# A change to a kernel

A Trainium2 kernel in raw Bass. Each change is traced through the code before it is run; then its result is given, and at the end why.

## The inputs

From the reference program:

~~~python
D_MODEL = 1024
BATCH = 1
SEQ = 512
DEPTH = 1
DEC_BATCH = 8
DEC_SEQ = 1
PAST_LEN = 4096
PAGE_SIZE = 128
D_RNN = D_MODEL
RG_BLOCKS = 8
RG_BW = D_RNN // RG_BLOCKS
CONV_W = 4
RG_C = 8.0
M_HEADS = 4
M_DK = D_MODEL // M_HEADS
M_DV = D_MODEL // M_HEADS
D_M = M_HEADS * M_DV
MLSTM_CHUNK = 128
D_FF = ((8 * D_MODEL // 3) + 255) // 256 * 256
N_MOD = 9
N_IN = D_RNN + 2 * M_HEADS * M_DK + 2 * D_M + 2 * M_HEADS + 2 * D_MODEL
EPS = 1e-6
kernel_name = 'griffin_mlstm_macaron_adaln_step'
~~~

The reference program's inputs, by name, type and shape:

~~~text
x_prompt: float32 [1, 512, 1024]
x_sample: float32 [8, 1, 1024]
state_conv: float32 [1, 8, 3, 1024]
state_rg_h: float32 [1, 8, 1024]
state_C: float32 [1, 8, 4, 256, 256]
state_n: float32 [1, 8, 4, 256]
state_m: float32 [1, 8, 4]
c_prompt: float32 [1, 1024]
c_sample: float32 [8, 1024]
w_ada: float32 [1, 1024, 9216]
b_ada: float32 [1, 9216]
g_norm1: float32 [1, 1024]
w_ff1_in: float32 [1, 1024, 5632]
w_ff1_out: float32 [1, 2816, 1024]
g_norm2: float32 [1, 1024]
w_in: float32 [1, 1024, 7176]
conv_w: float32 [1, 4, 1024]
conv_b: float32 [1, 1024]
w_rg_a: float32 [1, 8, 128, 128]
b_rg_a: float32 [1, 1024]
w_rg_i: float32 [1, 8, 128, 128]
b_rg_i: float32 [1, 1024]
rg_lambda: float32 [1, 1024]
b_ig: float32 [1, 4]
b_fg: float32 [1, 4]
w_br_a: float32 [1, 1024, 1024]
w_br_b: float32 [1, 1024, 1024]
w_out: float32 [1, 1024, 1024]
g_norm3: float32 [1, 1024]
w_ff2_in: float32 [1, 1024, 5632]
w_ff2_out: float32 [1, 2816, 1024]
g_final: float32 [1024]
~~~

## The kernel

This version passes the check below. Parts that the changes do not touch are left out, as marked.

~~~python
from contextlib import ExitStack
import numpy as np
import concourse.bass as bass
from concourse import mybir
from concourse.alu_op_type import AluOpType as ALU
F32 = mybir.dt.float32
F32R = mybir.dt.float32r
ACT = mybir.ActivationFunctionType
P = 128
D = 1024
KT = D // P
NP_ = 512
NB = 8
T = NP_ + NB
HALF = T // 2
D_FF = 2816
FT = D_FF // P
# ... lines 18 to 21 left out
CONV_W = 4
# ... lines 23 to 28 left out
LEAD = 2
BANKS = 4
# ... lines 31 to 41 left out
(SH1, SC1, GA1, SH2, SC2, GA2, SH3, SC3, GA3) = range(NMOD)
(V_G1, V_G2, V_G3, V_GF, V_CB, V_BA, V_BI, V_LAM, NVEC) = range(9)
RG_BUFS = 4
MIX = [("gates", 0)]
# ... lines 46 to 50 left out
EARLY = 4
# ... lines 52 to 65 left out
NMIX = len(MIX)
FIRST_OF = {what: min(i for i, key in enumerate(MIX) if key[0] == what) for what, _ in MIX}
C_FFI1 = 0
C_FFO1 = C_FFI1 + len(UP1) * UP1_LOOPS
C_MIX = C_FFO1 + 3 * KT
C_FFI2 = C_MIX + NMIX
# ... lines 72 to 75 left out
T_MIX = T_FFO1 + KT
T_FFI2 = T_MIX + NMIX
T_FFO2 = T_FFI2 + 2 * FT
T_OF = {key: T_MIX + i for i, key in enumerate(MIX)}
# ... lines 80 to 115 left out
M_NORM2 = M_ADA1 + UP1_LOOPS * BANKS
M_MIX = M_NORM2 + 3
JOB = {}
# ... lines 119 to 121 left out
M_NORM3 = M_MIX + len(JOB)
# ... lines 123 to 125 left out
S_XN2 = S_HID1 + FT
S_HA = S_XN2 + 2 + KT
S_HB = S_HA + KT
S_MG = S_HB + KT
S_XN3 = S_MG + KT
# ... lines 131 to 134 left out
ZW = T + NB + 1 + 3
ZH = ZW // 2
PRE = 2
def computed(m):
    return m + 1 - BANKS + NORM1_JOBS - len(MOD_GROUPS) * UP1_LOOPS * (m >= M_NORM2)
# ... lines 140 to 142 left out
def build(nc, xT, cT, w_ada, b_ada, ff1_in, ff1_out, w_mix, ff2_in, ff2_out, vecs, conv_w, w_rg,
# ... lines 144 to 146 left out
    with ctx:
        def sb(name, shape, dt=F32, stack=ctx):
            return stack.enter_context(nc.sbuf_tensor(name, shape, dt))
        def sem(name):
            return ctx.enter_context(nc.semaphore(name))
# ... lines 152 to 166 left out
        stc = sb("stc", [P, KT, CONV_W - 1, NB])
        sth = sb("sth", [P, KT, NB])
# ... lines 169 to 171 left out
        gain = sb("gain", [P, KT, NB + 1])
        vec = sb("vec", [P, NVEC, KT])
        cw = sb("cw", [P, KT, CONV_W])
        gb_t = sb("gb_t", [P, 1])
# ... lines 176 to 182 stand in the diff
        maskneg = sb("maskneg", [P, P])
        tb = [sb(f"tb{i}", [P, T]) for i in range(4)]
        ssq = sb("ssq", [P, T])
        ys = sb("ys", [P, KT, NB])
        tmp8 = sb("tmp8", [P, NB])
        aT = sb("aT", [P, CH, HEADS])
        stn = sb("stn", [P, HEADS, DT, NB])
        stm = sb("stm", [HEADS, NB])
# ... lines 191 to 197 stand in the diff
        arow = sb("arow", [P, 2, 4 * P], F32, pro_stack)
# ... lines 199 to 201 left out
        ma = sb("ma", [P, KT, T], F32, mix_stack)
# ... lines 203 to 209 left out
        k_0 = sb("k_0", [P, DT, T], F32, heads_stack)
# ... lines 211 to 223 stand in the diff
        mg_l = sb("mg_l", [P, KT, T], F32R, mg_stack)
# ... lines 225 to 241 left out
        n_cs, n_ho = KT * (CONV_W - 1) * NB, KT * (NB + 1)
# ... lines 243 to 249 stand in the diff
        def two(ap):
            return ap.rearrange("p (h n) -> p h n", h=2)
        def slot_view(t):
            return big[t % 2][:, :, 0:HALF]
# ... lines 254 to 257 left out
        chunk_done = sem("chunk_done")
        evac = [sem(f"evac{i}") for i in range(2)]
        job_done = sem("job_done")
        taken = [sem(f"taken{i}") for i in range(BANKS)]
        src_ready = sem("src_ready")
        hi_ready = sem("hi_ready")
        lo_ready = sem("lo_ready")
# ... lines 265 to 274 left out
        z_shift_hi = sem("z_shift_hi")
# ... lines 276 to 281 stand in the diff
        cs32_ready = sem("cs32_ready")
# ... lines 283 to 291 left out
        nrm_ready = sem("nrm_ready")
        root_ready = sem("root_ready")
        gain_ready = sem("gain_ready")
        rg_in = sem("rg_in")
        conv_done = sem("conv_done")
        conv_kept = sem("conv_kept")
        rg_ra = sem("rg_ra")
        rg_w = sem("rg_w")
        rg_sq = sem("rg_sq")
        exp_sp = sem("exp_sp")
        sp_abs = sem("sp_abs")
# ... lines 303 to 321 left out
        y_out = [sem(f"y_out{i}") for i in range(4)]
# ... lines 323 to 328 stand in the diff
            eng.wait_ge(taken[m % BANKS], m // BANKS + 1)
# ... lines 330 to 381 left out
        def _(pool):
# ... lines 383 to 393 left out
            nc.gpsimd.memset(eps_t[:, :], EPS).then_inc(const_ready, 1)
            pool.wait_ge(const_ready, 2)
            nc.gpsimd.tensor_tensor(sel2[:, :], ident[:, 0:NB], ident[:, 32:32 + NB], ALU.add).then_inc(const_ready, 1)
            nc.gpsimd.memset(qk_rows[:, :].bitcast(F32), 0.0).then_inc(const_ready, 1)
            nc.gpsimd.memset(fm_rows[:, :, :].bitcast(F32), 0.0).then_inc(const_ready, 1)
            pool.dma_start(cw[:, :, :], conv_w).then_inc(rg_in, 16)
# ... lines 400 to 409 stand in the diff
                pool.dma_start(cst_c[:, n % STATES, :, :], st_C[n].rearrange("p (d e) -> p d e", d=DT)
                               ).then_inc(c_in[n % STATES], 16)
            def store_state(n):
                wait_taken(pool, JOB["kq", n // NB, n % NB])
                pool.dma_start(o_Cs[n].rearrange("p (d e) -> p d e", d=DT), cst_c[:, n % STATES, :, :]
# ... lines 415 to 427 stand in the diff
            pool.dma_start(o_h, hout[:, :, :]).then_inc(state_out, 16)
# ... lines 429 to 436 left out
                    pool.dma_start(o_Cp[h, dt], cst[:, dt, :]).then_inc(cp_out, 16)
# ... lines 438 to 443 stand in the diff
                pool.wait_ge(c_out[i], 16 * len(range(i, HEADS * NB, STATES)))
        @block.tensor
        def _(pe):
            def product(c, c_expr, t, t_half, xh, xl, k0, n, first=True, last=True, ready=None):
                pe.wait_ge(w_lo_ready, c_expr + 1)
                if first and not (isinstance(t_half, int) and t_half == 0):
                    pe.wait_ge(evac[t % 2], t_half)
# ... lines 451 to 483 left out
            def unnormalised(index, c0, t0, m, ssq_count):
                def part(n, kts):
                    t = t0 + n
                    wh, wl = w_h[(c0 + n) % RING], w_l[(c0 + n) % RING]
                    if kts[0] == 0:
                        pe.wait_ge(w_lo_ready, c0 + n + 1)
                        pe.wait_ge(evac[t % 2], t // 2)
                    for kt in kts:
                        pe.wait_ge(z_lo, KT * (index - 1) + kt + 1)
                        w = slice(kt * P, (kt + 1) * P)
                        for s, (a, b) in enumerate(((wh, xn_h), (wh, xn_l), (wl, xn_h))):
                            for hf in range(2):
                                ins = nc.tensor.matmul(big[t % 2][:, hf, 0:ZH], a[:, w],
                                                       b[:, kt, hf * ZH:(hf + 1) * ZH],
                                                       start=kt == 0 and s == 0, stop=kt == KT - 1 and s == 2)
                        if kt == KT - 1:
                            ins.then_inc(chunk_done, 1)
# ... lines 501 to 513 stand in the diff
                for c in range(CH + 1):
                    t0 = min(c * P, T - P)
                    ins = nc.tensor.matmul(b[:, c:c + 1], ssq[:, t0:t0 + P], ones[:, 0:1], start=True, stop=True)
                ins.then_inc(job_done, 1)
            def norm_spread(index, m):
                prompt, samples = job(m + 1), job(m + 2)
                pe.wait_ge(root_ready, index + 1)
# ... lines 521 to 750 left out
        def _(act):
            A = nc.scalar.activation
            own = [0]
            def link(ins):
                own[0] += 1
                ins.then_inc(ach, 1)
                act.wait_ge(ach, own[0])
            def split(c, c_expr, need, width=KT * P, urgent=False):
                act.wait_ge(raw_in[c % RING], need)
                if not isinstance(c_expr, int) or c_expr >= RING:
                    act.wait_ge(chunk_done, c_expr - (RING - 1))
                from_ = 0
                if urgent:
                    from_ = width // 2
                    A(w_h[c % RING][:, 0:from_], raw[:, c % RING, 0:from_], ACT.Copy).then_inc(first_half, 1)
                A(w_h[c % RING][:, from_:width], raw[:, c % RING, from_:width], ACT.Copy).then_inc(w_hi_ready, 1)
            def arrivals(c):
                return 16 * (c // RING + 1)
# ... lines 769 to 775 left out
            def root(m):
                act.wait_ge(job_done, computed(m))
                A(rroot[:, :], bank[m % BANKS][:, 0:CH + 1], ACT.Sqrt, bias=eps_t[:, :],
                  scale=1.0 / D).then_inc(taken[m % BANKS], 1)
            def raw_high(index, kt, shift):
                act.wait_ge(gain_ready, index)
                if kt == 0:
                    A(xn_h[:, :, T:T + NB + 1], mod[:, shift * KT:(shift + 1) * KT, :], ACT.Copy).then_inc(z_shift_hi, 1)
# ... lines 784 to 802 stand in the diff
                def samples(kts):
# ... lines 804 to 822 stand in the diff
                    act.wait_ge(job_done, turned)
                A(out[0:NR, 0:n * P], bank[m % BANKS][0:NR, 0:n * P], ACT.Copy).then_inc(taken[m % BANKS], 1)
            def ffn(cb, tbase, pattern, loops, s_hid, sq_base, x_base):
# ... lines 826 to 844 left out
                def up(i, pattern):
                    A(warm[:, :], eps_t[0:1, :], ACT.Silu)
                    for k, kind in enumerate(pattern):
                        step(k, cb + k, tbase + PRE * (tbase != T_FFI1) + pattern[:k].count("P"), i, kind,
                             k + 1 < len(pattern))
                        for g, (t0, n) in enumerate(MOD_GROUPS):
                            if kind == "M" and pattern[:k + 1].count("M") == t0 + n:
                                take_rows(M_ADA1 + g, i * len(pattern) + (cb + k + 1), tb[2 + g], n,
                                          i * len(MOD_GROUPS) + computed(M_ADA1 - 1))
                first = 1 if tbase == T_FFI1 else 0
# ... lines 855 to 862 stand in the diff
                cb += loops * len(pattern)
                co = cb
                def turn(i):
                    for jj in range(2):
                        for k in range(3):
                            c = co + 3 * jj + k + LEAD
# ... lines 869 to 874 stand in the diff
                            raw_high(1, i * 2 + jj, SH2)
# ... lines 876 to 881 stand in the diff
                    turn(KT // 2 - 1)
# ... lines 883 to 886 left out
            A(cs[:, :, :], cs[:, :, :], ACT.Silu).then_inc(cs_ready, 1)
# ... lines 888 to 906 left out
            def first_high(g):
# ... lines 908 to 910 left out
                for kt in (2 * g, 2 * g + 1):
# ... lines 912 to 915 left out
                    A(xn_h[:, kt, 0:NP_], tb[kt % 4][:, 0:NP_], ACT.Identity,
                      bias=mod[:, 2 * kt + 1, 0:1]).then_inc(hi_ready, 1)
# ... lines 918 to 928 left out
            split(C_FFI1 + 2, C_FFI1 + 2, arrivals(C_FFI1 + 2))
            first_high(3)
            first_take(4)
# ... lines 932 to 959 stand in the diff
                        for hf in range(2):
# ... lines 961 to 966 stand in the diff
                    wait_taken(act, JOB["rga", j, 1])
                    A(rg_a[p][:, :], rg_r[p][:, :], ACT.Exp, scale=c8[:, 0, j:j + 1]).then_inc(rg_ra, 1)
                    act.wait_ge(rg_ra, 2 * j + 1)
                    A(rg_r[p][:, :], rg_r[p][:, :], ACT.Tanh, scale=c8[:, 1, j:j + 1]).then_inc(rg_ra, 1)
                for j in pair:
                    act.wait_ge(rg_w, j + 1)
                    A(rg_v[j % 2][:, :], rg_v[j % 2][:, :], ACT.Sqrt).then_inc(rg_sq, 1)
            def small_job(key):
# ... lines 975 to 1002 left out
                elif kind == "qk":
                    act.wait_ge(job_done, computed(m))
                    A(qk_rows[0:NB, :], src[0:NB, :], ACT.Copy).then_inc(qk_hi, 1)
                elif kind == "kq":
# ... lines 1007 to 1010 left out
                    A(cst_c[:, n % STATES, :, :], cst_c[:, n % STATES, :, :], ACT.Identity,
# ... lines 1012 to 1018 stand in the diff
                src = slot_view(t)
                e = evac[t % 2]
                if i < PRE:
                    pass
# ... lines 1023 to 1029 stand in the diff
                      bias=vec[:, V_CB, j:j + 1]).then_inc(e, 1)
                elif what in "qkv":
                    h, dt = divmod(j, DT)
                    if what == "v":
                        dst = v_t
                        if h == 0:
                            act.wait_ge(lo_ready, S_HA + KT)
# ... lines 1037 to 1039 left out
                    A(two(dst[:, dt, :]), src, ACT.Copy).then_inc(e, 1)
                elif what == "gb" and j < EARLY:
                    A(two(sgb[j]), src, ACT.Sigmoid).then_inc(e, 1)
                elif what == "ga":
                    if j < 2:
# ... lines 1045 to 1051 stand in the diff
                        act.wait_ge(src_ready, sources(S_HB) + j)
                    else:
                        wait_evac(act, T_OF["brb", j - 1])
                    A(two(tb[0 if what != "o" else 2][:, :]), src, ACT.Sigmoid).then_inc(e, 1)
                for jj in RG_SCAN.get(i, ()):
                    high(S_HA + jj, hb_h[:, jj, :], rg_u[jj % RG_BUFS])
                if what == "o":
                    high(S_HB + j, hb_h[:, j, :], hm[:, j % DT, :])
# ... lines 1060 to 1065 stand in the diff
                if i == F_EXP_AT:
                    act.wait_ge(f_abs, 1)
                    A(tb[3][0:HEADS, :], tb[3][0:HEADS, :], ACT.Exp, scale=-1.0).then_inc(f_exp, 1)
                elif i == ROW_EXP_AT:
                    act.wait_ge(row_arg, 1)
# ... lines 1071 to 1082 stand in the diff
        @block.vector
        def _(dve):
            V = nc.vector
            own = [0]
            def link(ins):
                own[0] += 1
                ins.then_inc(dch, 1)
                dve.wait_ge(dch, own[0])
            def split(c, c_expr, width=KT * P, urgent=None):
                from_ = 0
                if urgent is not None:
                    from_ = width // 2
                    dve.wait_ge(first_half, urgent)
                    V.tensor_tensor(w_l[c % RING][:, 0:from_], raw[:, c % RING, 0:from_],
                                    w_h[c % RING][:, 0:from_], ALU.subtract)
                dve.wait_ge(w_hi_ready, c_expr + 1)
                V.tensor_tensor(w_l[c % RING][:, from_:width], raw[:, c % RING, from_:width],
                                w_h[c % RING][:, from_:width], ALU.subtract).then_inc(w_lo_ready, 1)
            def low(s, out, src, hi):
                dve.wait_ge(hi_ready, s + 1)
                V.tensor_tensor(out, src, hi, ALU.subtract).then_inc(lo_ready, 1)
# ... lines 1104 to 1124 left out
            def inverse_root(m):
                wait_taken(dve, m)
                V.reciprocal(rroot[:, :], rroot[:, :]).then_inc(root_ready, 1)
                return bank[(m + 1) % BANKS][:, 0:NP_], bank[(m + 2) % BANKS][:, 0:NB]
            def raw_low(index, kt, shift):
                V.tensor_tensor(ys[:, kt, :], x[:, kt, NP_:T], gain[:, kt, 1:], ALU.mult).then_inc(z_rows, 1)
                if kt == 0:
                    dve.wait_ge(z_shift_hi, index)
                    V.tensor_tensor(xn_l[:, :, T:T + NB + 1], mod[:, shift * KT:(shift + 1) * KT, :],
                                    xn_h[:, :, T:T + NB + 1], ALU.subtract)
                dve.wait_ge(z_hi, KT * (index - 1) + kt + 1)
# ... lines 1136 to 1173 stand in the diff
                link(V.tensor_tensor(ys[:, :, :], ys[:, :, :], rs8[:, :].unsqueeze(1).broadcast_to([P, KT, NB]),
# ... lines 1175 to 1182 stand in the diff
                for kt in range(KT):
                    dve.wait_ge(hi_ready, s_base + LOW_AT[kt] + 1)
                    V.scalar_tensor_tensor(xn_l[:, kt, 0:NP_], tb[kt % 4][:, 0:NP_],
                                           mod[:, shift * KT + kt, 0:1], xn_h[:, kt, 0:NP_],
                                           ALU.add, ALU.subtract).then_inc(lo_ready, 1)
                    if kt == 2:
# ... lines 1189 to 1200 stand in the diff
                V.scalar_tensor_tensor(x[:, kt, 0:HALF], big_t[:, 0, 0:HALF], mod[:, gate, 0:1],
                                       x[:, kt, 0:HALF], ALU.mult, ALU.add)
                V.scalar_tensor_tensor(x[:, kt, HALF:NP_], big_t[:, 1, 0:NP_ - HALF], mod[:, gate, 0:1],
                                       x[:, kt, HALF:NP_], ALU.mult, ALU.add)
                V.tensor_tensor(tmp8[:, :], big_t[:, 1, NP_ - HALF:HALF], mod[:, gate, 1:],
                                ALU.mult).then_inc(evac[t % 2], 1)
                dve.wait_ge(evac[t % 2], ready_count)
                V.tensor_tensor(x[:, kt, NP_:T], x[:, kt, NP_:T], tmp8[:, :], ALU.add).then_inc(x_ready, 1)
            def ffn(cb, tbase, pattern, loops, s_hid, gate, sq_base):
# ... lines 1210 to 1242 left out
                if first:
# ... lines 1244 to 1253 stand in the diff
                if "M" in pattern:
# ... lines 1255 to 1266 left out
                def turn(i):
                    for jj in range(2):
# ... lines 1269 to 1273 left out
                        dve.wait_ge(chunk_done, i * 6 + (co + 3 * jj + 3))
                        add_gated(to + jj, i * 2 + jj, i * 2 + (jj + gate), i + ((to + jj) // 2 + 1))
                        add_squares(i * 2 + (sq_base + jj), False)
                        if tbase == T_FFI1:
# ... lines 1278 to 1283 stand in the diff
                        turn(i)
                    turn(KT // 2 - 1)
            def log1p_times2z(z, z2, p):
                link(V.tensor_tensor(z2, z, z, ALU.mult))
                link(V.tensor_scalar(p, z2, 1.0 / 19, None, ALU.mult))
                for n in range(17, 1, -2):
# ... lines 1290 to 1295 stand in the diff
                first, n = ADA_GROUPS[g]
# ... lines 1297 to 1310 left out
            def first_norm(g):
                pair = slice(2 * g, 2 * g + 2)
# ... lines 1313 to 1317 left out
                def prompt(kt):
                    if kt >= 4:
                        dve.wait_ge(lo_ready, S_XN1 + 3 * ((kt - 4) // 2) + 2 + kt % 2)
                    ins = V.scalar_tensor_tensor(tb[kt % 4][:, 0:NP_], x[:, kt, 0:NP_], gain[:, kt, 0:1],
                                                 bank[B_RSTD][:, 0:NP_], ALU.mult, ALU.mult)
                    ins.then_inc(nrm_ready if kt < KT - 1 else taken[B_RSTD], 1)
# ... lines 1324 to 1360 left out
            first_norm(3)
# ... lines 1362 to 1395 stand in the diff
                    if w < NC - 1:
                        link(ins)
# ... lines 1398 to 1418 stand in the diff
            def gate_rows(stage):
                f, ig, m = row_f[:, :], row_i[:, :], row_m[:, :]
# ... lines 1421 to 1427 stand in the diff
                    link(V.tensor_scalar(t1, t3, 2.0, None, ALU.add))
                    link(V.reciprocal(t1, t1))
# ... lines 1430 to 1482 left out
            def small_job(key):
# ... lines 1484 to 1549 left out
                elif kind == "kq":
                    done()
                    sample_state(h, b, src, free)
                    if b == NB - 1:
# ... lines 1554 to 1560 stand in the diff
                    rg_scan(jj)
                    rg_low(jj)
                if what == "xrg":
                    conv(j)
                elif what == "bra":
                    dve.wait_ge(chunk_done, C_MIX + i + 1)
                    wait_evac(dve, T_OF["ga", j])
                    V.tensor_tensor(two(ma[:, j, :]), two(ma[:, j, :]), slot_view(t), ALU.mult).then_inc(evac[t % 2], 1)
                elif what == "brb":
# ... lines 1570 to 1575 left out
                    gate = sgb[j] if j < EARLY else tb[0][:, :]
# ... lines 1577 to 1593 left out
                for key in AFTER[i]:
# ... lines 1595 to 1601 stand in the diff
            dve.wait_ge(job_done, computed(M_NORM4 + 2))
# ... lines 1603 to 1631 left out
    gates = np.zeros((D, P), f32)
# ... lines 1633 to 1699 left out
~~~

## The check

Each version is built for the chip and then run in the instruction-level simulator with its race detector on. The run must end, and the outputs must be finite and agree with the reference within bounds. A version can fail by a data race, a semaphore race, a deadlock, NaN or inf, wrong values, a read of memory that it has not written, or a refusal by the build. The simulator fills memory that was never written with NaN and refuses most reads of bytes that still belong to an earlier tile.

## Change 1, to the kernel above

~~~diff
--- before.py
+++ after.py
@@ -176,7 +176,10 @@
         warm = sb("warm", [1, 1])
         rroot = sb("rroot", [P, CH + 1])
         eps_t = sb("eps_t", [P, 1])
-        zsh = sb("zsh", [P, 3])
+        sp = sb("sp", [P, 4, KT])
+        c8 = sb("c8", [P, 2, KT])
+        stc_sum = sb("stc_sum", [P, KT, NB])
+        stc_term = sb("stc_term", [P, KT, NB])
         rs8 = sb("rs8", [P, NB])
         ident = sb("ident", [P, P])
         ones = sb("ones", [P, P])
@@ -191,7 +194,7 @@
         hid_stack = ExitStack()
         hid_h = sb("hid_h", [P, FT, T], F32R, hid_stack)
         hid_l = sb("hid_l", [P, FT, T], F32R, hid_stack)
-        zt = sb("zt", [P, 3, T], F32, hid_stack)
+        z_up = sb("z_up", [P, 2 * ZW + NP_], F32, hid_stack)
         hid_stack.close()
         pro_stack = ExitStack()
         adaw = sb("adaw", [P, ADA_FIRST, KT * P], F32, pro_stack)
@@ -211,13 +214,13 @@
         rg_stack = ExitStack()
         ma_flat = ma[:, :, :].rearrange("p k t -> p (k t)")
         n_x = CONV_W - 1 + T
+        z_mix = ma_flat[:, 2 * (T + n_x):2 * (T + n_x + ZW) + NP_]
         rg_u = [sb(f"rg_u{i}", [P, T], F32, rg_stack)[:, :] for i in range(2)]
         rg_u += [ma[:, i, :] for i in range(2)]
         rg_x = [sb(f"rg_x{i}", [P, n_x], F32, rg_stack)[:, :] for i in range(2)]
         rg_x += [ma_flat[:, 2 * T + i * n_x:2 * T + (i + 1) * n_x] for i in range(2)]
         rg_r, rg_i, rg_a, rg_v = ([sb(f"rg_{n}{i}", [P, T], F32, rg_stack) for i in range(2)] for n in "riav")
         wrg = sb("wrg", [P, 2, KT, P], F32, rg_stack)
-        c8 = sb("c8", [P, 2, KT], F32, rg_stack)
         rg_stack.close()
         mg_stack = ExitStack()
         mg_h = sb("mg_h", [P, KT, T], F32R, mg_stack)
@@ -243,7 +246,6 @@
         convs = ssq[:, 0:n_cs].rearrange("p (k j b) -> p k j b", k=KT, j=CONV_W - 1)
         hout = ssq[:, n_cs:n_cs + n_ho].rearrange("p (k n) -> p k n", k=KT)
         convp = ssq[:, n_cs + n_ho:n_cs + n_ho + KT * (CONV_W - 1)].rearrange("p (k j) -> p k j", k=KT)
-        sp = ssq[:, T - 4 * KT:T].rearrange("p (a k) -> p a k", a=4)
         cst = tb[1][:, 0:DT * (HD + 1)].rearrange("p (d e) -> p d e", d=DT)
         big = [ctx.enter_context(nc.psum_tensor(f"big{i}", [P, 2, 512], F32)) for i in range(2)]
         bank = [ctx.enter_context(nc.psum_tensor(f"bank{i}", [P, 512], F32)) for i in range(BANKS)]
@@ -276,6 +278,9 @@
         z_lo = sem("z_lo")
         z_free = sem("z_free")
         z_scaled = sem("z_scaled")
+        z_samples = sem("z_samples")
+        z_taken = sem("z_taken")
+        stc_part = sem("stc_part")
         z_gate = sem("z_gate")
         z_pair = sem("z_pair")
         cs_zero = sem("cs_zero")
@@ -323,6 +328,10 @@
         dch = sem("dch")
         ach = sem("ach")
         block = ctx.enter_context(nc.Block())
+        def z_tile(flat, n):
+            return flat[:, n * ZW:(n + 1) * ZW]
+        def z_root(flat):
+            return flat[:, 2 * ZW:2 * ZW + NP_]
         def wait_evac(eng, t):
             eng.wait_ge(evac[t % 2], t // 2 + 1)
         def wait_taken(eng, m):
@@ -400,10 +409,21 @@
             pool.dma_start(gb_t[:, :], gate_b).then_inc(rg_in, 16)
             pool.dma_start(stn[:, :, :, :], st_n).then_inc(rg_in, 16)
             pool.dma_start(stm[:, :], st_m).then_inc(rg_in, 16)
+            pool.wait_ge(chunk_done, C_FFO1)
+            pool.dma_start(stc[:, :, :, :], st_conv).then_inc(rg_in, 16)
+            pool.dma_start(sth[:, :, :], st_h).then_inc(rg_in, 16)
+            pool.wait_ge(rg_in, 16 * 6)
+            def stc_tap(out, w):
+                nc.gpsimd.tensor_tensor(out[:, :, :], stc[:, :, w, :], cw[:, :, w].unsqueeze(2).broadcast_to([P, KT, NB]),
+                                        ALU.mult).then_inc(stc_part, 1)
+            stc_tap(stc_sum, 0)
+            for w in range(1, CONV_W - 1):
+                stc_tap(stc_term, w)
+                pool.wait_ge(stc_part, 2 * w)
+                nc.gpsimd.tensor_tensor(stc_sum[:, :, :], stc_sum[:, :, :], stc_term[:, :, :], ALU.add).then_inc(stc_part, 1)
+                pool.wait_ge(stc_part, 2 * w + 1)
             pool.wait_ge(chunk_done, C_MIX)
             pool.dma_start(wrg[:, :, :, :], w_rg).then_inc(rg_in, 16)
-            pool.dma_start(stc[:, :, :, :], st_conv).then_inc(rg_in, 16)
-            pool.dma_start(sth[:, :, :], st_h).then_inc(rg_in, 16)
             def load_state(n):
                 if n >= STATES:
                     pool.wait_ge(c_out[n % STATES], 16 * (n // STATES))
@@ -415,13 +435,33 @@
                                ).then_inc(c_out[n % STATES], 16)
             for n in range(STATES):
                 load_state(n)
+            def scaled(index, n, t0, m, flat):
+                rows = z_tile(flat, n)
+                wait_evac(pool, t0 + n)
+                if n == 0:
+                    wait_taken(pool, m + 1)
+                    wait_taken(pool, m + 2)
+                    if index == 1:
+                        pool.wait_ge(rg_in, 16 * 7)
+                        nc.gpsimd.tensor_tensor(rows[:, T:T + 1], rows[:, T:T + 1], gb_t[:, :], ALU.add)
+                nc.gpsimd.tensor_tensor(rows[:, 0:NP_], rows[:, 0:NP_], z_root(flat), ALU.mult)
+                nc.gpsimd.tensor_tensor(rows[:, NP_:T], rows[:, NP_:T], rs8[:, :], ALU.mult).then_inc(z_samples, 1)
+                pool.wait_ge(z_samples, PRE * (index - 1) + n + 1)
+                nc.gpsimd.tensor_tensor(rows[:, NP_:T], rows[:, NP_:T], rows[:, T + 1:T + 1 + NB], ALU.add
+                                        ).then_inc(z_scaled, 1)
+            for n in range(PRE):
+                scaled(1, n, T_MIX, M_NORM2, z_mix)
+            nc.gpsimd.tensor_copy(convs[:, :, 0:CONV_W - 2, :], stc[:, :, 1:CONV_W - 1, :]).then_inc(conv_kept, 1)
             for j in range(KT):
                 xr = rg_x[j % RG_BUFS]
-                wait_evac(pool, T_OF["xrg", j])
+                if j == 0:
+                    pool.wait_ge(z_taken, 1)
+                else:
+                    wait_evac(pool, T_OF["xrg", j])
                 nc.gpsimd.tensor_copy(convp[:, j, :], xr[:, NP_:NP_ + CONV_W - 1]).then_inc(conv_kept, 1)
                 nc.gpsimd.tensor_copy(convs[:, j, CONV_W - 2, :], xr[:, CONV_W - 1 + NP_:CONV_W - 1 + T]
                                       ).then_inc(conv_kept, 1)
-            pool.wait_ge(conv_kept, 2 * KT)
+            pool.wait_ge(conv_kept, 2 * KT + 1)
             pool.wait_ge(lo_ready, S_HA + KT)
             pool.dma_start(o_convp, convp[:, :, :]).then_inc(state_out, 16)
             pool.dma_start(o_convs, convs[:, :, :, :]).then_inc(state_out, 16)
@@ -438,6 +478,8 @@
             pool.wait_ge(states_ready, HEADS)
             pool.dma_start(o_ns, stn[:, :, :, :]).then_inc(state_out, 16)
             pool.dma_start(o_m, row_m[:, NP_ - 1:T]).then_inc(state_out, 16)
+            for n in range(PRE):
+                scaled(2, n, T_FFI2, M_NORM3, z_up)
             pool.wait_ge(state_out, 16 * 5)
             pool.wait_ge(cp_out, 16 * HEADS * DT)
             for i in range(STATES):
@@ -501,13 +543,12 @@
                         elif n == 1:
                             ins.then_inc(z_free, 1)
                 pe.wait_ge(pad_zero, 2)
-                part(0, range(0, 5))
+                part(0, range(0, 4))
                 norm_sum(m, ssq_count)
-                part(0, range(5, 7))
+                part(0, range(4, 5))
                 norm_spread(index, m)
-                part(1, range(0, 7))
-                part(0, range(7, 8))
-                part(1, range(7, 8))
+                part(0, range(5, KT))
+                part(1, range(0, KT))
             def norm_sum(m, ssq_count):
                 pe.wait_ge(ssq_ready, ssq_count)
                 b = job(m)
@@ -784,19 +825,21 @@
                 A(xn_h[:, kt, 0:NP_], x[:, kt, 0:NP_], ACT.Identity, scale=gain[:, kt, 0:1])
                 act.wait_ge(z_rows, KT * (index - 1) + kt + 1)
                 A(xn_h[:, kt, NP_:T], ys[:, kt, :], ACT.Copy).then_inc(z_hi, 1)
-            def norm(index, m, shift, s_base, c0, evict):
+            def norm(index, m, shift, s_base, c0, t0, flat):
                 split(c0 + LEAD, c0 + LEAD, arrivals(c0 + LEAD))
                 root(m)
+                act.wait_ge(job_done, computed(m + 1))
+                A(z_root(flat), bank[(m + 1) % BANKS][:, 0:NP_], ACT.Copy).then_inc(taken[(m + 1) % BANKS], 1)
+                def copy_out(n):
+                    act.wait_ge(chunk_done, c0 + n + 1)
+                    A(two(z_tile(flat, n)), big[(t0 + n) % 2][:, :, 0:ZH], ACT.Copy).then_inc(evac[(t0 + n) % 2], 1)
                 def free(kt):
                     if kt < KT - 1:
                         act.wait_ge(z_free, (KT - 1) * (index - 1) + kt + 1)
                     else:
                         act.wait_ge(chunk_done, c0 + PRE)
                 def prompt(kt):
-                    if kt < KT - 1:
-                        act.wait_ge(nrm_ready, index * (KT - 1) + kt + 1)
-                    else:
-                        wait_taken(act, m + 1)
+                    act.wait_ge(nrm_ready, index * KT + kt)
                     free(kt)
                     A(xn_h[:, kt, 0:NP_], tb[kt % 4][:, 0:NP_], ACT.Identity,
                       bias=mod[:, shift * KT + kt, 0:1]).then_inc(hi_ready, 1)
@@ -804,19 +847,19 @@
                     act.wait_ge(src_ready, sources(s_base) + 1)
                     free(kts.stop - 1)
                     A(xn_h[:, kts, NP_:T], ys[:, kts, :], ACT.Copy).then_inc(hi_ready, 1)
+                copy_out(0)
                 prompt(0)
                 prompt(1)
                 prompt(2)
                 samples(slice(0, KT // 2))
+                split(c0 + LEAD + 1, c0 + LEAD + 1, arrivals(c0 + LEAD + 1))
                 prompt(3)
                 prompt(4)
-                evict(0)
                 prompt(5)
+                copy_out(1)
                 samples(slice(KT // 2, KT))
-                evict(1)
                 prompt(6)
                 prompt(7)
-                split(c0 + LEAD + 1, c0 + LEAD + 1, arrivals(c0 + LEAD + 1))
             def take_rows(m, c_done, out, n, turned):
                 act.wait_ge(chunk_done, c_done)
                 if not isinstance(turned, int) or turned > 0:
@@ -855,8 +898,12 @@
                 if first:
                     up(0, UP1_TURN0)
                 else:
+                    act.wait_ge(z_scaled, PRE + 1)
+                    gate = z_tile(z_up, 0)
+                    A(gate[:, 0:NP_], gate[:, 0:NP_], ACT.Silu, bias=gate[:, T:T + 1])
+                    A(gate[:, NP_:T], gate[:, NP_:T], ACT.Silu).then_inc(z_gate, 1)
                     act.wait_ge(z_pair, 1)
-                    A(hid_h[:, 0, :], zt[:, 1, :], ACT.Copy).then_inc(hi_ready, 1)
+                    A(hid_h[:, 0, :], z_tile(z_up, 1)[:, 0:T], ACT.Copy).then_inc(hi_ready, 1)
                     cb += PRE
                 with act.Fori(first, loops) as i:
                     up(i, pattern)
@@ -869,6 +916,8 @@
                             if isinstance(i, int) and i * 6 + c >= C_END:
                                 continue
                             split(c, i * 6 + c, i * (16 * 6 // RING) + arrivals(c), FFO_CHUNKS[(k + LEAD) % 3][1] * P)
+                        if isinstance(i, int) and i * 2 + jj == KT - 1:
+                            A(warm[:, :], eps_t[0:1, :], ACT.Sqrt)
                         act.wait_ge(x_ready, i * 2 + (x_base + jj + 1))
                         squares(i * 2 + (sq_base + jj), i * 2 + jj)
                         if tbase == T_FFI1:
@@ -876,6 +925,9 @@
                 if tbase == T_FFI1:
                     for i in range(KT // 2):
                         turn(i)
+                        if i == 1:
+                            act.wait_ge(sp_abs, 1)
+                            A(sp[:, 1, :], sp[:, 0, :], ACT.Exp, scale=-1.0).then_inc(exp_sp, 1)
                 else:
                     with act.Fori(0, KT // 2 - 1) as i:
                         turn(i)
@@ -932,28 +984,28 @@
             ffn(C_FFI1, T_FFI1, UP1, UP1_LOOPS, S_HID1, KT, 0)
             def evict_mix(n):
                 act.wait_ge(z_scaled, n + 1)
-                rows, e = ma[:, 6 + n, :], evac[(T_MIX + n) % 2]
+                rows = z_tile(z_mix, n)
                 if n == 0:
                     act.wait_ge(rg_in, 16 * 7)
                     for p0, row in ((0, row_i), (32, row_f)):
                         part = slice(p0, p0 + HEADS)
-                        A(row[:, 0:NP_], rows[part, 0:NP_], ACT.Identity, bias=zsh[part, 2:3])
+                        A(row[:, 0:NP_], rows[part, 0:NP_], ACT.Identity, bias=rows[part, T:T + 1])
                         ins = A(row[:, NP_:T], rows[part, NP_:T], ACT.Identity, bias=gb_t[part, :])
-                    ins.then_inc(e, 1)
+                    ins.then_inc(z_taken, 1)
                 else:
-                    A(rg_x[0][:, CONV_W - 1:CONV_W - 1 + NP_], rows[:, 0:NP_], ACT.Identity, bias=zsh[:, 1:2])
+                    A(rg_x[0][:, CONV_W - 1:CONV_W - 1 + NP_], rows[:, 0:NP_], ACT.Identity, bias=rows[:, T:T + 1])
                     link(A(rg_x[0][:, CONV_W - 1 + NP_:], rows[:, NP_:T], ACT.Copy))
                     A(rg_u[0], rg_x[0][:, CONV_W - 1:], ACT.Identity, scale=cw[:, 0, CONV_W - 1:CONV_W],
-                      bias=vec[:, V_CB, 0:1]).then_inc(e, 1)
-            norm(1, M_NORM2, SH2, S_XN2, C_MIX, evict_mix)
-            act.wait_ge(sp_abs, 1)
-            A(sp[:, 1, :], sp[:, 0, :], ACT.Exp, scale=-1.0).then_inc(exp_sp, 1)
+                      bias=vec[:, V_CB, 0:1]).then_inc(z_taken, 1)
+            norm(1, M_NORM2, SH2, S_XN2, C_MIX, T_MIX, z_mix)
+            evict_mix(1)
             def take(key, out, in_, func, **kw):
                 m = JOB[key]
                 act.wait_ge(job_done, computed(m))
                 return A(out, in_, func, **kw).then_inc(taken[m % BANKS], 1)
             def rg_gates(pair):
-                act.wait_ge(lo_ready, S_HA + pair[0])
+                if pair[0]:
+                    act.wait_ge(rg_w, pair[0])
                 for j in pair:
                     p = j % 2
                     for dst, kind, bias in ((rg_r, "rga", V_BA), (rg_i, "rgi", V_BI)):
@@ -961,6 +1013,7 @@
                             key = (kind, j, hf)
                             take(key, dst[p][:, hf * HALF:(hf + 1) * HALF], bank[JOB[key] % BANKS][:, 0:HALF],
                                  ACT.Sigmoid, bias=vec[:, bias, j:j + 1])
+                act.wait_ge(lo_ready, S_HA + pair[0])
                 for j in pair:
                     p = j % 2
                     wait_taken(act, JOB["rga", j, 0])
@@ -1012,7 +1065,10 @@
                       scale=rsb[:, h, 1, b:b + 1]).then_inc(c_scaled, 1)
             for i, (what, j) in enumerate(MIX):
                 c = C_MIX + i + LEAD
-                if i >= PRE:
+                if i == PRE - 1:
+                    split(c + 1, c + 1, arrivals(c + 1))
+                    evict_mix(0)
+                elif i > PRE:
                     split(c, c, arrivals(c))
                 t = T_MIX + i
                 act.wait_ge(chunk_done, C_MIX + i + 1)
@@ -1023,7 +1079,7 @@
                 elif what == "xrg":
                     if j >= RG_BUFS:
                         act.wait_ge(conv_done, j - RG_BUFS + 1)
-                        act.wait_ge(conv_kept, 2 * (j - RG_BUFS + 1))
+                        act.wait_ge(conv_kept, 2 * (j - RG_BUFS + 1) + 1)
                         act.wait_ge(lo_ready, S_HA + j - RG_BUFS + 1)
                     A(two(rg_x[j % RG_BUFS][:, CONV_W - 1:]), src, ACT.Copy)
                     A(two(rg_u[j % RG_BUFS]), src, ACT.Identity, scale=cw[:, j, CONV_W - 1:CONV_W],
@@ -1045,7 +1101,7 @@
                         act.wait_ge(lo_ready, S_HA + KT)
                     elif j < 5:
                         act.wait_ge(conv_done, KT)
-                        act.wait_ge(conv_kept, 2 * KT)
+                        act.wait_ge(conv_kept, 2 * KT + 1)
                     A(two(ma[:, j, :]), src, ACT.Sigmoid).then_inc(e, 1)
                 elif what in ("gb", "o"):
                     if what == "o":
@@ -1060,6 +1116,8 @@
                 elif what == "brb":
                     high(S_MG + j, mg_h[:, j, :], tb[1][:, :])
                 elif what == "out":
+                    if j == KT - 1:
+                        A(warm[:, :], eps_t[0:1, :], ACT.Sqrt)
                     act.wait_ge(x_ready, KT + j + 1)
                     squares(2 * KT + j, j)
                     raw_high(2, j, SH3)
@@ -1071,12 +1129,7 @@
                     A(rs[:, :, :], rs[:, :, :], ACT.Exp).then_inc(row_exp, 1)
                 for key in AFTER[i]:
                     small_job(key)
-            def evict_up(n):
-                if n == 0:
-                    act.wait_ge(z_scaled, PRE + 1)
-                    A(zt[:, 0, 0:NP_], zt[:, 0, 0:NP_], ACT.Silu, bias=zsh[:, 0:1])
-                    A(zt[:, 0, NP_:T], zt[:, 0, NP_:T], ACT.Silu).then_inc(z_gate, 1)
-            norm(2, M_NORM3, SH3, S_XN3, C_FFI2, evict_up)
+            norm(2, M_NORM3, SH3, S_XN3, C_FFI2, T_FFI2, z_up)
             act.wait_ge(state_out, 16 * 5)
             ffn(C_FFI2, T_FFI2, UP2, UP2_LOOPS, S_HID2, 3 * KT, 2 * KT)
             root(M_NORM4)
@@ -1136,38 +1189,14 @@
                 V.scalar_tensor_tensor(xn_l[:, kt, 0:NP_], x[:, kt, 0:NP_], gain[:, kt, 0:1], xn_h[:, kt, 0:NP_],
                                        ALU.mult, ALU.subtract)
                 V.tensor_tensor(xn_l[:, kt, NP_:T], ys[:, kt, :], xn_h[:, kt, NP_:T], ALU.subtract).then_inc(z_lo, 1)
-            def norm(index, m, shift, s_base, c0, t0, out):
+            def norm(index, m, shift, s_base, c0, flat):
+                rstd_s = inverse_root(m)[1]
                 split(c0 + LEAD, c0 + LEAD)
-                rstd_p, rstd_s = inverse_root(m)
-                dve.wait_ge(job_done, computed(m + 1))
-                def scaled(n):
-                    rows = out[n]
-                    b = big[(t0 + n) % 2]
-                    dve.wait_ge(chunk_done, c0 + n + 1)
-                    V.tensor_tensor(rows[:, 0:ZH], b[:, 0, 0:ZH], out[2][:, 0:ZH], ALU.mult)
-                    V.tensor_tensor(rows[:, ZH:NP_], b[:, 1, 0:NP_ - ZH], out[2][:, ZH:NP_], ALU.mult)
-                    V.tensor_copy(zsh[:, n:n + 1], b[:, 1, T - ZH:T - ZH + 1])
-                    link(V.tensor_tensor(rows[:, NP_:T], b[:, 1, NP_ - ZH:T - ZH], rs8[:, :], ALU.mult))
-                    ins = V.tensor_tensor(rows[:, NP_:T], rows[:, NP_:T], b[:, 1, T - ZH + 1:T - ZH + 1 + NB], ALU.add)
-                    if index == 1:
-                        if n == 0:
-                            dve.wait_ge(rg_in, 16 * 7)
-                            ins = V.tensor_tensor(zsh[:, 2:3], zsh[:, 0:1], gb_t[:, :], ALU.add)
-                        ins.then_inc(z_scaled, 1)
-                    else:
-                        ins.then_inc(evac[(t0 + n) % 2], 1)
-                        wait_evac(dve, t0 + n)
-                        V.tensor_copy(zsh[:, 2:3], zsh[:, n:n + 1]).then_inc(z_scaled, 1)
                 def prompt(kt):
                     if kt >= 4:
                         dve.wait_ge(lo_ready, s_base + LOW_AT[kt - 4] + 1)
-                    ins = V.scalar_tensor_tensor(tb[kt % 4][:, 0:NP_], x[:, kt, 0:NP_], gain[:, kt, 0:1], rstd_p,
-                                                 ALU.mult, ALU.mult)
-                    if kt < KT - 1:
-                        ins.then_inc(nrm_ready, 1)
-                    else:
-                        ins.then_inc(taken[(m + 1) % BANKS], 1)
-                prompt(0)
+                    V.scalar_tensor_tensor(tb[kt % 4][:, 0:NP_], x[:, kt, 0:NP_], gain[:, kt, 0:1], z_root(flat),
+                                           ALU.mult, ALU.mult).then_inc(nrm_ready, 1)
                 dve.wait_ge(job_done, computed(m + 2))
                 V.tensor_copy(rs8[:, :], rstd_s).then_inc(taken[(m + 2) % BANKS], 1)
                 wait_taken(dve, m + 2)
@@ -1175,8 +1204,9 @@
                                      ALU.mult))
                 V.tensor_tensor(ys[:, :, :], ys[:, :, :], mod[:, shift * KT:(shift + 1) * KT, 1:],
                                 ALU.add).then_inc(src_ready, 1)
-                prompt(1)
-                link(V.tensor_copy(out[2][:, 0:NP_], rstd_p))
+                wait_taken(dve, m + 1)
+                for kt in range(4):
+                    prompt(kt)
                 def low_samples(n):
                     kts = slice(n * KT // 2, (n + 1) * KT // 2)
                     low(s_base + LOW_SAMPLES[n], xn_l[:, kts, NP_:T], ys[:, kts, :], xn_h[:, kts, NP_:T])
@@ -1189,12 +1219,8 @@
                         low_samples(0)
                     elif kt == 5:
                         low_samples(1)
-                    if kt == 3:
-                        scaled(0)
-                    elif kt == 4:
-                        scaled(1)
-                    if kt + 2 < KT:
-                        prompt(kt + 2)
+                    if kt + 4 < KT:
+                        prompt(kt + 4)
                 split(c0 + LEAD + 1, c0 + LEAD + 1)
             def add_gated(t, kt, gate, ready_count):
                 big_t = big[t % 2]
@@ -1244,10 +1270,12 @@
                     turn(0, UP1_TURN0)
                 else:
                     dve.wait_ge(z_gate, 1)
-                    V.scalar_tensor_tensor(zt[:, 1, 0:NP_], zt[:, 1, 0:NP_], zsh[:, 1:2], zt[:, 0, 0:NP_],
+                    dve.wait_ge(z_scaled, 2 * PRE)
+                    silu, up = z_tile(z_up, 0), z_tile(z_up, 1)
+                    V.scalar_tensor_tensor(up[:, 0:NP_], up[:, 0:NP_], up[:, T:T + 1], silu[:, 0:NP_],
                                            ALU.add, ALU.mult)
-                    V.tensor_tensor(zt[:, 1, NP_:T], zt[:, 1, NP_:T], zt[:, 0, NP_:T], ALU.mult).then_inc(z_pair, 1)
-                    low(s_hid, hid_l[:, 0, :], zt[:, 1, :], hid_h[:, 0, :])
+                    V.tensor_tensor(up[:, NP_:T], up[:, NP_:T], silu[:, NP_:T], ALU.mult).then_inc(z_pair, 1)
+                    low(s_hid, hid_l[:, 0, :], up[:, 0:T], hid_h[:, 0, :])
                     cb += PRE
                 with dve.Fori(first, loops) as i:
                     turn(i)
@@ -1278,6 +1306,10 @@
                             raw_low(1, i * 2 + jj, SH2)
                 if tbase == T_FFI1:
                     for i in range(KT // 2):
+                        if i == 1:
+                            V.scalar_tensor_tensor(sp[:, 0, :], lam, -1.0, lam, ALU.mult, ALU.max).then_inc(sp_abs, 1)
+                        elif i == 2:
+                            decay()
                         turn(i)
                 else:
                     with dve.Fori(0, KT // 2 - 1) as i:
@@ -1290,6 +1322,17 @@
                     link(V.scalar_tensor_tensor(p, p, 1.0 / n, z2, ALU.add, ALU.mult))
                 link(V.scalar_tensor_tensor(p, p, 1.0, z, ALU.add, ALU.mult))
                 link(V.tensor_scalar(p, p, 2.0, None, ALU.mult))
+            lam = vec[:, V_LAM, :]
+            def decay():
+                dve.wait_ge(exp_sp, 1)
+                link(V.tensor_scalar(sp[:, 2, :], sp[:, 1, :], 2.0, None, ALU.add))
+                link(V.reciprocal(sp[:, 2, :], sp[:, 2, :]))
+                link(V.tensor_tensor(sp[:, 2, :], sp[:, 2, :], sp[:, 1, :], ALU.mult))
+                log1p_times2z(sp[:, 2, :], sp[:, 3, :], sp[:, 1, :])
+                link(V.tensor_scalar(sp[:, 0, :], lam, -1.0, 0.0, ALU.mult, ALU.max))
+                link(V.tensor_tensor(sp[:, 0, :], sp[:, 0, :], sp[:, 1, :], ALU.add))
+                link(V.tensor_scalar(c8[:, 0, :], sp[:, 0, :], -8.0, None, ALU.mult))
+                link(V.tensor_scalar(c8[:, 1, :], sp[:, 0, :], 8.0, None, ALU.mult))
             def first_mods(g):
                 if g == 0:
                     dve.wait_ge(small_in, 16 * 2)
@@ -1362,34 +1405,20 @@
             split(C_FFI1 + 2, C_FFI1 + 2)
             first_mods(4)
             ffn(C_FFI1, T_FFI1, UP1, UP1_LOOPS, S_HID1, GA1 * KT, KT)
-            norm(1, M_NORM2, SH2, S_XN2, C_MIX, T_MIX, [ma[:, n, :] for n in (6, 7, 5)])
-            lam = vec[:, V_LAM, :]
-            V.scalar_tensor_tensor(sp[:, 0, :], lam, -1.0, lam, ALU.mult, ALU.max).then_inc(sp_abs, 1)
+            norm(1, M_NORM2, SH2, S_XN2, C_MIX, z_mix)
             for xr in rg_x:
-                V.memset(xr[:, 0:CONV_W - 1], 0.0)
-            dve.wait_ge(exp_sp, 1)
-            link(V.tensor_scalar(sp[:, 2, :], sp[:, 1, :], 2.0, None, ALU.add))
-            link(V.reciprocal(sp[:, 2, :], sp[:, 2, :]))
-            link(V.tensor_tensor(sp[:, 2, :], sp[:, 2, :], sp[:, 1, :], ALU.mult))
-            log1p_times2z(sp[:, 2, :], sp[:, 3, :], sp[:, 1, :])
-            link(V.tensor_scalar(sp[:, 0, :], lam, -1.0, 0.0, ALU.mult, ALU.max))
-            link(V.tensor_tensor(sp[:, 0, :], sp[:, 0, :], sp[:, 1, :], ALU.add))
-            link(V.tensor_scalar(c8[:, 0, :], sp[:, 0, :], -8.0, None, ALU.mult))
-            link(V.tensor_scalar(c8[:, 1, :], sp[:, 0, :], 8.0, None, ALU.mult))
+                ins = V.memset(xr[:, 0:CONV_W - 1], 0.0)
+            link(ins)
             def conv(j):
                 xr, u = rg_x[j % RG_BUFS], rg_u[j % RG_BUFS]
                 NC = CONV_W - 1
                 if j == 0:
                     dve.wait_ge(rg_in, 16 * 7)
-                    link(V.tensor_copy(convs[:, :, 0:NC - 1, :], stc[:, :, 1:NC, :]))
-                    for w in range(NC):
-                        ins = V.tensor_tensor(stc[:, :, w, :], stc[:, :, w, :],
-                                              cw[:, :, w].unsqueeze(2).broadcast_to([P, KT, NB]), ALU.mult)
-                    link(ins)
-                    for w in range(1, NC):
-                        link(V.tensor_tensor(stc[:, :, 0, :], stc[:, :, 0, :], stc[:, :, w, :], ALU.add))
-                wait_evac(dve, T_OF["xrg", j])
-                V.tensor_tensor(u[:, NP_:T], u[:, NP_:T], stc[:, j, 0, :], ALU.add)
+                    dve.wait_ge(stc_part, 2 * NC - 1)
+                    dve.wait_ge(z_taken, 1)
+                else:
+                    wait_evac(dve, T_OF["xrg", j])
+                V.tensor_tensor(u[:, NP_:T], u[:, NP_:T], stc_sum[:, j, :], ALU.add)
                 for w in range(NC):
                     ins = V.scalar_tensor_tensor(u[:, 0:NP_], xr[:, w:w + NP_], cw[:, j, w:w + 1], u[:, 0:NP_],
                                                  ALU.mult, ALU.add)
@@ -1398,21 +1427,21 @@
                 ins.then_inc(conv_done, 1)
             def rg_weight(j):
                 p = j % 2
-                a, v, th = rg_a[p], rg_v[p], rg_r[p]
+                a, v, th, u = rg_a[p], rg_v[p], rg_r[p], rg_u[j % RG_BUFS]
                 for hf in range(2):
                     wait_taken(dve, JOB["rgi", j, hf])
-                link(V.tensor_tensor(rg_i[p][:, :], rg_i[p][:, :], rg_u[j % RG_BUFS], ALU.mult))
+                link(V.tensor_tensor(u[:, :], u[:, :], rg_i[p][:, :], ALU.mult))
                 dve.wait_ge(rg_ra, 2 * j + 2)
                 link(V.tensor_tensor(v[:, :], a[:, :], a[:, :], ALU.mult))
                 V.scalar_tensor_tensor(v[:, :], v[:, :], 1.0, th[:, :], ALU.add, ALU.mult).then_inc(rg_w, 1)
             def rg_scan(j):
                 p = j % 2
-                a, v, u, ig = rg_a[p], rg_v[p], rg_u[j % RG_BUFS], rg_i[p]
+                a, v, u = rg_a[p], rg_v[p], rg_u[j % RG_BUFS]
                 dve.wait_ge(rg_sq, j + 1)
-                link(V.tensor_tensor(ig[:, :], ig[:, :], v[:, :], ALU.mult))
-                V.tensor_tensor_scan(u[:, 0:NP_], a[:, 0:NP_], ig[:, 0:NP_], 0.0, ALU.mult, ALU.add)
-                link(V.tensor_tensor(u[:, NP_:T], a[:, NP_:T], sth[:, j, :], ALU.mult))
-                link(V.tensor_tensor(u[:, NP_:T], u[:, NP_:T], ig[:, NP_:T], ALU.add))
+                V.tensor_tensor(tmp8[:, :], a[:, NP_:T], sth[:, j, :], ALU.mult)
+                link(V.tensor_tensor(u[:, :], u[:, :], v[:, :], ALU.mult))
+                V.tensor_tensor_scan(u[:, 0:NP_], a[:, 0:NP_], u[:, 0:NP_], 0.0, ALU.mult, ALU.add)
+                link(V.tensor_tensor(u[:, NP_:T], u[:, NP_:T], tmp8[:, :], ALU.add))
                 V.tensor_copy(hout[:, j, :], u[:, NP_ - 1:T]).then_inc(src_ready, 1)
             def rg_low(j):
                 low(S_HA + j, hb_l[:, j, :], rg_u[j % RG_BUFS], hb_h[:, j, :])
@@ -1421,7 +1450,7 @@
                 t1, t2, t3 = (t[0:HEADS, :] for t in tb[1:])
                 s = slice(NP_, T)
                 if stage == 0:
-                    wait_evac(dve, T_OF["gates", 0])
+                    dve.wait_ge(z_taken, 2)
                     V.scalar_tensor_tensor(t3, f, -1.0, f, ALU.mult, ALU.max).then_inc(f_abs, 1)
                 elif stage == 1:
                     dve.wait_ge(f_exp, 1)
@@ -1554,7 +1583,9 @@
                         sample_outputs(h)
             for i, (what, j) in enumerate(MIX):
                 c = C_MIX + i + LEAD
-                if i >= PRE:
+                if i == PRE - 1:
+                    split(c + 1, c + 1)
+                elif i > PRE:
                     split(c, c)
                 t = T_MIX + i
                 for jj in RG_SCAN.get(i, ()):
@@ -1595,7 +1626,7 @@
                     small_job(key)
                 for jj in RG_AT.get(i, ()):
                     rg_weight(jj)
-            norm(2, M_NORM3, SH3, S_XN3, C_FFI2, T_FFI2, [zt[:, n, :] for n in range(3)])
+            norm(2, M_NORM3, SH3, S_XN3, C_FFI2, z_up)
             dve.wait_ge(state_out, 16 * 5)
             ffn(C_FFI2, T_FFI2, UP2, UP2_LOOPS, S_HID2, GA3 * KT, 3 * KT)
             rstd_p, rstd_s = inverse_root(M_NORM4)
~~~

### Trace

1. Hunks in order.
 - Buffers: `zsh` goes. `sp`, `c8`, `stc_sum`, `stc_term` become permanent. `zt` [P,3,520] becomes `z_up` [P,1576]. `z_mix` is a view of `ma`. `sp` leaves `ssq`.
 - Semaphores `z_samples`, `z_taken`, `stc_part`; helpers `z_tile`, `z_root`.
 - Pool: `stc`/`sth` loads move earlier, tap sums added, `scaled` added for both norms, `convs` copy added.
 - PE: the order of `part` calls.
 - ACT: `norm` copies the root and both PSUM tiles; `evict_mix` is called later and in reverse order; `Exp` for `sp` moves into ffn 1; `rg_gates` waits change; splits move.
 - DVE: `norm` loses its PSUM work on `big` and bank m+1; `decay` moves into ffn 1; `conv`, `rg_weight`, `rg_scan`, `gate_rows` change.

2. Extents. T=520, n_x=523, ZW=532, ZH=266. `z_mix` starts at 2·1043=2086 and ends at 2·1575+512=3662, inside 4160. `rg_x[3]` ends at 1040+2·523=2086, so the two touch without overlap. `z_up` needs 1576 floats against 1560 before, 64 bytes more; the permanent additions are about 700 bytes. The space total cannot be formed from the printed lines.

3. Tap sums. `rg_in` before the wait holds cw, gb_t, stn, stm, stc, sth: six increments, and `wait_ge(rg_in, 16 * 6)` needs all six, since `wrg` is issued later. `stc_part`: tap 0 gives 1; w=1 gives 2, waits 2, the add gives 3, waits 3; w=2 gives 4, waits 4, 5, waits 5. DVE waits 2·3−1=5 before reading `stc_sum`. The in-place sum and the rewriting of `stc_term` are both separated by waits. Operands are SBUF, legal for Pool.

4. Could norm(1) deadlock? ACT: split C_MIX+2, then `root` waits on `norm_sum`, which PE issues after `part(0, range(0, 4))`; that needs only `z_lo` from ffn 1. DVE `inverse_root` follows `taken[m]`. PE then runs kt 4 and `norm_spread`. ACT copies the root on `computed(m + 1)`, then `copy_out(0)` waits on chunk_done C_MIX+1, reached after kt 5..7 with no ACT help. DVE `prompt` waits `taken` of m+1, already given by that copy. ACT `prompt(0)` wants `nrm_ready` 8: first_norm gave 7 and this norm's first makes 8. For kt=7 it is 15=7+8; index 2, kt=0 gives 16=7+8+1. The counts agree, and the chain has no cycle.

5. DVE's four early prompts use tb[0..3]. `prompt(4)` reuses tb[0] after `hi_ready` for kt 0 and after the DVE read of tb[0], whose `lo_ready` is waited. The ACT order P0 P1 P2 S P3 P4 P5 S P6 P7 is the old one, so `LOW_AT` still fits; its values are left out. At norm 2, `norm_sum` required all squares first, which the DVE additions had consumed.

6. PSUM. `copy_out` reads 2×266 columns, exactly what `part` writes, and increments evac once per tile. The former increments in `evict_mix` became `z_taken`, and those in DVE `scaled` are gone, so evac totals are kept. PE's next product into the same `big` waits on evac. ACT reads bank m+1 while DVE reads bank m+2: different banks, so the collision the Trainium skill describes on its PSUM page does not arise.

7. Pool `scaled`. Is each input ordered? Rows come from `wait_evac`, the root from `taken` m+1, `rs8` from `taken` m+2. The gb add touches column T only; the multiplications touch 0:512 and 512:520; the last add reads 521:529. Its read of the multiplied samples waits `z_samples` 1, 2 for norm 1 and 3, 4 for norm 2. The skill's GPSIMD page warns about a core reading partitions another core wrote; here every operand keeps its partitions and the dependent pair has a wait besides. `z_scaled` goes 1, 2, 3, 4; readers want 1, 2, 3 (=PRE+1) and 4 (=2·PRE).

8. Reversed evictions. `evict_mix(1)` now precedes the ACT wait `rg_in, 16 * 7` yet reads `cw`. Is the load ordered? It waits `z_scaled` 2, and Pool itself passed `rg_in` 16·7 inside `scaled(1, 0)`. The order is transitive. `z_taken` becomes 1 from n=1 and 2 from n=0. Pool j=0 and `conv(0)` want 1 (rg_x[0], rg_u[0]); `gate_rows` stage 0 wants 2. Were `F_EXP_AT` 0, ACT would wait `f_abs` before `evict_mix(0)`; that constant is left out, so nothing rests on it.

9. Splits. At i=1 both engines split C_MIX+1+2+1=C_MIX+4; i=2 does none; i=3 does C_MIX+5. With C_MIX+2 and C_MIX+3 done in norm, each chunk is split once, in the same order on both engines.

10. Lifetime of `z_mix`. First write: ACT root copy after `computed(m + 1)`; PE completes in order, so ffn 1's reads of the overlaid hid bytes are finished. Later `ga` writes to ma rows 4 to 7 come from ACT after both `evict_mix` calls, hence after Pool's `z_scaled` 2. DVE's reads of the root ended before the `nrm_ready` waits ACT passed. Ordered.

11. `convs` lies in `ssq`. Pool's copy follows `taken` m+1, which ACT gave after PE's later job, so `norm_sum` has read `ssq`. `conv_kept` gains one first: j=4 waits 2·1+1=3, the totals wait 2·8+1=17. All printed waits are shifted.

12. `decay`. DVE sets `sp_abs` before turn 1; ACT takes it after turn 1 and gives `exp_sp`; DVE waits before turn 2. ACT's turn 1 needs only DVE's turn 1, already issued. `sp[:, 0, :]` is rewritten after `exp_sp`. `c8` reaches ACT through conv and the gate jobs; `lam` and `decay` are bound before the ffn call.

13. `rg_weight` overwrites `rg_u` in place. Could PE still read it for rga? DVE waits both rgi `taken`; ACT takes rga before rgi in its strict FIFO, each after job_done, so both products are done. `rg_i` and `rg_r` are rewritten by the next pair after `rg_w` ≥ pair[0], when the last reads of both slots are over; `rg_a` still waits `lo_ready`. That `rg_w` value was already awaited before the previous Sqrt, so no new cycle.

14. `rg_scan`. `tmp8` = a·h and u·v are both complete at the link; the in-place scan covers 0:512 with identical patterns; the add covers 512:520 and links, finishing the scan before the `hout` copy. The value is a·h + gated input, as before. xrg j+4 still waits `lo_ready` S_HA+j+1 before reusing u.

15. ffn 2. Pool issues the `state_out` DMAs before `scaled(2, …)`, so ACT's `state_out` 16·5 is not blocked by it. ACT silus tile 0 after `z_scaled` 3, DVE multiplies tile 1 after `z_gate` and `z_scaled` 4, and both copies into hid use columns 0:520. What lies under the extra 64 bytes of `z_up` is left out. The removed DVE `rg_in` wait reappears in `conv(0)`, ahead of the `cw` and `sth` reads.

16. Weighing. No printed line yields a race, a short count or a cycle. The riskiest new access is `evict_mix(1)` reading `cw` and the scaled rows before ACT's own `rg_in` wait, closed by `act.wait_ge(z_scaled, n + 1)` behind Pool's `rg_in` wait. The unseen schedule constants and space total remain. The forecast is a pass.

Verdict before the run: it passes the check (chance of passing: 82 in 100).

### Result

The version passed the check. It also gave the right result on a Trainium2 chip.

## Why change 1 passed

A near version failed with a data race:

~~~text
RaceCondition: Single-core race (core 0)
READ(rg_x0) without proper synchronization with prior op WRITE(rg_x0) which is DVE instruction #403, but this READ is only synchronized with DVE instructions through #396.
Prior Instruction I-9332 : DVE Memset out=[dt.float32@rg_x0_set:[[523, 128], [1, 3]]] mode=Const constant=0 
[cut]
~~~

From that version to this one:

~~~diff
--- before.py
+++ after.py
@@ -1408,5 +1408,6 @@
             norm(1, M_NORM2, SH2, S_XN2, C_MIX, z_mix)
             for xr in rg_x:
-                V.memset(xr[:, 0:CONV_W - 1], 0.0)
+                ins = V.memset(xr[:, 0:CONV_W - 1], 0.0)
+            link(ins)
             def conv(j):
                 xr, u = rg_x[j % RG_BUFS], rg_u[j % RG_BUFS]
~~~

The weakest place is the zero padding in `rg_x`. DVE writes it with `V.memset(xr[:, 0:CONV_W - 1], 0.0)`. `conv(0)` reads it on the same engine through `xr[:, w:w + NP_]`, for w = 0, 1, 2.

In the passing kernel the memsets were followed by the linked decay chain, starting `link(V.tensor_scalar(sp[:, 2, :], …))`, and then by the linked `stc` operations in `conv(0)`. Each `link` makes DVE wait on its own completion. The change moves decay into ffn 1 and the tap sums to Pool. The waits left in `conv(0)` ahead of its first tap are `rg_in`, `stc_part` and `z_taken`, and none is raised by these memsets. The new `link(ins)` waits for the last memset, and thereby for all four on an in-order engine.

The near version lacks exactly that line. Its message names DVE Memset #403 on `rg_x0`, width 3, with the READ synchronized only through #396. The reader is not named; likely it is the first `scalar_tensor_tensor` of `conv(0)`.

The deciding rule is the Trainium skill's, on its VectorE page: DRAIN does not make a same-engine read-after-write safe. The detector enforces the same. No chip run of the near version is shown.

The trace in hindsight. The forecast was right, but no step tested the line the near run exposes. Step 12 follows `decay` and never asks what its links protected where they stood.

Step 4, "that needs only `z_lo` from ffn 1": `part(0)` also waits `w_lo_ready`, `evac` and `pad_zero`. Step 12, "needs only DVE's turn 1": ACT's turn also waits `raw_in` and `chunk_done` in `split`. Step 15, "reappears in conv(0)": `dve.wait_ge(rg_in, 16 * 7)` already stood there.

The recounted numbers hold, among them 3662 of 4160, `nrm_ready` 8, 15 and 16, and `conv_kept` 3 and 17. The pass settles for this build the doubts over space and, in step 8, over `F_EXP_AT`; both rested on left-out lines.

To carry over. When a block of linked DVE work is moved away, check each unlinked write that stood before it: the block's self-waits may have been all that ordered that write with a later read on the same engine.
